# Chunk-major layout for the split activations, earlier splitting of the output weights into the freed chunks, and a new order inside the TensorE attention slot

A Trainium2 kernel in raw Bass, reviewed for correctness before it was run.

## The reference

~~~python
import jax, jax.numpy as jnp
from jax import lax
import numpy as np
D_MODEL = 1024
BATCH = 1
SEQ = 1024
DEPTH = 1
DEC_BATCH = 8
DEC_SEQ = 16
PAST_LEN = 1024
CHUNK = 64
D_MIX = D_MODEL
D_ATTN = D_MIX // 2
D_POOL = D_MIX - D_ATTN
HEAD_DIM = 64
N_Q_HEADS = D_ATTN // HEAD_DIM
N_KV_HEADS = 2
Q_PER_KV = N_Q_HEADS // N_KV_HEADS
D_KV = N_KV_HEADS * HEAD_DIM
WINDOW = 128
WIN_CHUNKS = WINDOW // CHUNK
ROPE_THETA = 10000.0
POOL_WINDOWS = (2, 4, 8, 16)
N_POOL_GROUPS = len(POOL_WINDOWS)
POOL_GROUP = D_POOL // N_POOL_GROUPS
POOL_HIST = max(POOL_WINDOWS) - 1
D_IN = D_ATTN + 2 * D_KV + D_ATTN + D_POOL + D_POOL
LN_EPS = 1e-5
DN_ALPHA = (2 * DEPTH) ** 0.25
DN_BETA = (8 * DEPTH) ** -0.25
NEG_INF = -1e30
kernel_name = "hybrid_swa_sink_pool_streaming_step"
def _layer_norm(x):
    xf = x.astype(jnp.float32)
    mu = jnp.mean(xf, axis=-1, keepdims=True)
    var = jnp.mean(jnp.square(xf - mu), axis=-1, keepdims=True)
    return (xf - mu) * lax.rsqrt(var + LN_EPS)
def _rope(t, pos):
    half = HEAD_DIM // 2
    inv = ROPE_THETA ** (-jnp.arange(half, dtype=jnp.float32) / half)
    ang = pos.astype(jnp.float32)[:, None] * inv[None, :]
    cos = jnp.cos(ang)[None, :, None, :]
    sin = jnp.sin(ang)[None, :, None, :]
    tf = t.astype(jnp.float32)
    t1, t2 = tf[..., :half], tf[..., half:]
    return jnp.concatenate([t1 * cos - t2 * sin, t2 * cos + t1 * sin], axis=-1).astype(t.dtype)
def _front(x, c, pos, w_ada, b_ada, w_in):
    B, L, _ = x.shape
    mod = jax.nn.silu(c) @ w_ada + b_ada
    shift, scale, gate = jnp.split(mod, 3, axis=-1)
    h = (_layer_norm(x) * (1.0 + scale[:, None, :].astype(jnp.float32))
         + shift[:, None, :].astype(jnp.float32)).astype(x.dtype)
    proj = h @ w_in
    cuts = np.cumsum([D_ATTN, D_KV, D_KV, D_ATTN, D_POOL])
    q, k, v, g_attn, u, g_pool = jnp.split(proj, cuts, axis=-1)
    q = _rope(q.reshape(B, L, N_Q_HEADS, HEAD_DIM), pos)
    k = _rope(k.reshape(B, L, N_KV_HEADS, HEAD_DIM), pos)
    v = v.reshape(B, L, N_KV_HEADS, HEAD_DIM)
    return q, k, v, g_attn, u, g_pool, gate
def _sink_attention(q, k, v, q_pos, k_pos, sinks):
    B, N, Lq = q.shape[:3]
    qg = q.reshape(B, N, Lq, N_KV_HEADS, Q_PER_KV, HEAD_DIM)
    s = jnp.einsum('bnqhgd,bnkhd->bnhgqk', qg, k).astype(jnp.float32) * (HEAD_DIM ** -0.5)
    dc = (q_pos // CHUNK)[:, :, None] - (k_pos // CHUNK)[:, None, :]
    mask = (k_pos[:, None, :] >= 0) & (dc >= 0) & (dc <= WIN_CHUNKS)
    s = jnp.where(mask[None, :, None, None], s, NEG_INF)
    sk = sinks.astype(jnp.float32).reshape(N_KV_HEADS, Q_PER_KV)[None, None, :, :, None, None]
    m = jnp.maximum(jnp.max(s, axis=-1, keepdims=True), sk)
    p = jnp.exp(s - m)
    p = (p / (jnp.sum(p, axis=-1, keepdims=True) + jnp.exp(sk - m))).astype(v.dtype)
    o = jnp.einsum('bnhgqk,bnkhd->bnqhgd', p, v)
    return o.reshape(B, N, Lq, D_ATTN)
def _attn_prompt(q, k, v, sinks):
    B, T = q.shape[:2]
    n_c = T // CHUNK
    qb = q.reshape(B, n_c, CHUNK, N_Q_HEADS, HEAD_DIM)
    def band(t):
        tb = t.reshape(B, n_c, CHUNK, N_KV_HEADS, HEAD_DIM)
        tp = jnp.pad(tb, ((0, 0), (WIN_CHUNKS, 0), (0, 0), (0, 0), (0, 0)))
        return jnp.concatenate([tp[:, j:j + n_c] for j in range(WIN_CHUNKS + 1)], axis=2)
    kp = jnp.arange(-WIN_CHUNKS * CHUNK, T, dtype=jnp.int32).reshape(n_c + WIN_CHUNKS, CHUNK)
    k_pos = jnp.concatenate([kp[j:j + n_c] for j in range(WIN_CHUNKS + 1)], axis=1)
    q_pos = jnp.arange(T, dtype=jnp.int32).reshape(n_c, CHUNK)
    o = _sink_attention(qb, band(k), band(v), q_pos, k_pos, sinks)
    return o.reshape(B, T, D_ATTN)
def _attn_sample(q, k_all, v_all, q_pos, k_pos, sinks):
    o = _sink_attention(q[:, None], k_all[:, None], v_all[:, None], q_pos[None], k_pos[None], sinks)
    return o[:, 0]
def _pool_mix(u, hist, pos0, w_pool, pool_scale):
    B, L, _ = u.shape
    P = hist.shape[1]
    ue = jnp.concatenate([hist, u], axis=1).astype(jnp.float32)
    cs = jnp.pad(jnp.cumsum(ue, axis=1), ((0, 0), (1, 0), (0, 0)))
    pos = pos0 + jnp.arange(L, dtype=jnp.int32)
    outs = []
    for g, w in enumerate(POOL_WINDOWS):
        sl = slice(g * POOL_GROUP, (g + 1) * POOL_GROUP)
        s = cs[:, P + 1:P + 1 + L, sl] - cs[:, P + 1 - w:P + 1 - w + L, sl]
        cnt = jnp.minimum(pos + 1, w).astype(jnp.float32)
        outs.append(s / cnt[None, :, None])
    d = (jnp.concatenate(outs, axis=-1) - u.astype(jnp.float32)).reshape(B, L, N_POOL_GROUPS, POOL_GROUP)
    z = jnp.einsum('blgc,gcd->blgd', d, w_pool.astype(jnp.float32)).reshape(B, L, D_POOL)
    return (z * pool_scale.astype(jnp.float32)).astype(u.dtype)
def _back(x, o_attn, g_attn, o_pool, g_pool, gate, w_out, ln_g, ln_b):
    mixed = jnp.concatenate([o_attn * jax.nn.silu(g_attn), o_pool * jax.nn.silu(g_pool)], axis=-1)
    y = mixed @ w_out
    r = DN_ALPHA * x + gate[:, None, :] * y
    return (_layer_norm(r) * ln_g.astype(jnp.float32) + ln_b.astype(jnp.float32)).astype(x.dtype)
def setup_inputs(seed: int = 0) -> dict:
    key = jax.random.key(seed)
    ks = jax.random.split(key, 16)
    f32 = jnp.float32
    rows = min(WINDOW, PAST_LEN)
    nrm = lambda k, s, sc: jax.random.normal(k, s, f32) * sc
    w_in = nrm(ks[7], (DEPTH, D_MODEL, D_IN), D_MODEL ** -0.5)
    v0 = D_ATTN + D_KV
    w_in = w_in.at[:, :, v0:v0 + D_KV].multiply(DN_BETA)
    return {
        "x_prompt": nrm(ks[0], (BATCH, SEQ, D_MODEL), 1.0),
        "x_sample": nrm(ks[1], (DEC_BATCH, DEC_SEQ, D_MODEL), 1.0),
        "cache_k": nrm(ks[2], (DEPTH, DEC_BATCH, rows, N_KV_HEADS, HEAD_DIM), 1.0),
        "cache_v": nrm(ks[3], (DEPTH, DEC_BATCH, rows, N_KV_HEADS, HEAD_DIM), DN_BETA),
        "state_pool": nrm(ks[4], (DEPTH, DEC_BATCH, POOL_HIST, D_POOL), 1.0),
        "c_prompt": nrm(ks[5], (BATCH, D_MODEL), 1.0),
        "c_sample": nrm(ks[6], (DEC_BATCH, D_MODEL), 1.0),
        "w_ada": nrm(ks[8], (DEPTH, D_MODEL, 3 * D_MODEL), 0.5 * D_MODEL ** -0.5),
        "b_ada": nrm(ks[9], (DEPTH, 3 * D_MODEL), 0.02),
        "w_in": w_in,
        "attn_sinks": nrm(ks[10], (DEPTH, N_Q_HEADS), 0.5),
        "w_pool": nrm(ks[11], (DEPTH, N_POOL_GROUPS, POOL_GROUP, POOL_GROUP), POOL_GROUP ** -0.5),
        "pool_scale": 1.0 + nrm(ks[12], (DEPTH, D_POOL), 0.1),
        "w_out": nrm(ks[13], (DEPTH, D_MIX, D_MODEL), DN_BETA * D_MIX ** -0.5),
        "ln_g": 1.0 + nrm(ks[14], (DEPTH, D_MODEL), 0.05),
        "ln_b": nrm(ks[15], (DEPTH, D_MODEL), 0.02),
    }
def reference(x_prompt, x_sample, cache_k, cache_v, state_pool, c_prompt, c_sample,
              w_ada, b_ada, w_in, attn_sinks, w_pool, pool_scale, w_out, ln_g, ln_b):
    T = x_prompt.shape[1]
    L = x_sample.shape[1]
    rows = cache_k.shape[2]
    pos_p = jnp.arange(T, dtype=jnp.int32)
    pos_s = PAST_LEN + jnp.arange(L, dtype=jnp.int32)
    k_pos_s = jnp.concatenate([jnp.arange(PAST_LEN - rows, PAST_LEN, dtype=jnp.int32), pos_s])
    yp, ys = x_prompt, x_sample
    nkp, nvp, nup, nks, nvs, nus = [], [], [], [], [], []
    for l in range(DEPTH):
        q, k, v, ga, u, gp, gate = _front(yp, c_prompt, pos_p, w_ada[l], b_ada[l], w_in[l])
        o_a = _attn_prompt(q, k, v, attn_sinks[l])
        hist0 = jnp.zeros((yp.shape[0], POOL_HIST, D_POOL), u.dtype)
        o_p = _pool_mix(u, hist0, 0, w_pool[l], pool_scale[l])
        yp = _back(yp, o_a, ga, o_p, gp, gate, w_out[l], ln_g[l], ln_b[l])
        nkp.append(k[:, -WINDOW:])
        nvp.append(v[:, -WINDOW:])
        nup.append(u[:, -POOL_HIST:])
        q, k, v, ga, u, gp, gate = _front(ys, c_sample, pos_s, w_ada[l], b_ada[l], w_in[l])
        k_all = jnp.concatenate([cache_k[l].astype(k.dtype), k], axis=1)
        v_all = jnp.concatenate([cache_v[l].astype(v.dtype), v], axis=1)
        o_a = _attn_sample(q, k_all, v_all, pos_s, k_pos_s, attn_sinks[l])
        hist = state_pool[l].astype(u.dtype)
        o_p = _pool_mix(u, hist, PAST_LEN, w_pool[l], pool_scale[l])
        ys = _back(ys, o_a, ga, o_p, gp, gate, w_out[l], ln_g[l], ln_b[l])
        nks.append(k_all[:, -rows:])
        nvs.append(v_all[:, -rows:])
        nus.append(jnp.concatenate([hist, u], axis=1)[:, -POOL_HIST:])
    return (yp, ys, jnp.stack(nkp), jnp.stack(nvp), jnp.stack(nup),
            jnp.stack(nks), jnp.stack(nvs), jnp.stack(nus))
_drawn_inputs = setup_inputs
def setup_inputs(seed=0):
    import zlib
    import numpy as np
    out = dict(_drawn_inputs(seed))
    spreads = {}
    factors = {'state_pool': 5.01, 'attn_sinks': 8.0, 'pool_scale': 8.0, 'ln_b': 2.869}
    for name, (base, spread) in spreads.items():
        noise = np.random.default_rng([zlib.crc32(name.encode()), seed]).standard_normal(out[name].shape)
        drawn = base * np.exp(spread * noise) if base else spread * noise
        out[name] = __import__('jax').numpy.asarray(drawn.astype(out[name].dtype))
    for name, factor in factors.items():
        out[name] = (out[name] * factor).astype(out[name].dtype)
    return out
~~~

## The kernel before

This version passed the check below.

Parts that the change does not touch are left out, as marked.

~~~python
import concourse.bass as bass
from concourse import mybir
import numpy as np
F32 = mybir.dt.float32
F32R = mybir.dt.float32r
ALU = mybir.AluOpType
ACT = mybir.ActivationFunctionType
AX = mybir.AxisListType
P = 128
D = 1024
SEQ = 1024
NSEQ = 8
LS = 16
TOK = SEQ + NSEQ * LS
KT = D // P
TILES = TOK // P
NCH = 3
CW = TOK // NCH
PW2 = SEQ - 2 * CW
HD = 64
QB = 64
NQ = 16
WIN = 128
HIST = 15
NSP = NSEQ // 2
NSTEP = NQ + NSP
ALPHA = float(2.0 ** 0.25)
EPS = 1e-5
SCALE = HD ** -0.5
UE = HIST + SEQ
UW = UE + NSEQ * (HIST + LS)
UB = (UW + 7) // 8 * 8
ADA = [0, 2, 1, 3, 4, 5]
K_BLK, V_BLK = 0, 1
GA_BLK = [2, 3, 4, 5]
Q_BLK = [6, 7, 8, 9]
GROUPS = [3, 2, 1, 0]
U_BLK = [10 + 2 * GROUPS.index(g) for g in range(4)]
GP_BLK = [11 + 2 * GROUPS.index(g) for g in range(4)]
NBLK = 18
RAW = 4
XS = 6
# ... lines 43 to 62 left out
UNITS = unit_list()
NU = len(UNITS)
BLOCK_OF = {"k": [K_BLK], "v": [V_BLK], "ga": GA_BLK, "q": Q_BLK, "u": U_BLK, "gp": GP_BLK}
# ... lines 66 to 68 left out
LAST_UNIT = {block_of(n): n for n in range(NU) if block_of(n) is not None}
FIRST_UNIT = {block_of(n): n for n in reversed(range(NU)) if block_of(n) is not None}
LAST_PROJ = max(LAST_UNIT.values())
FREED_BY_ACT = ("v", "u", "r")
# ... lines 73 to 75 left out
def count(kinds, n):
    return sum(UNITS[m][0] in kinds for m in range(n + 1))
def unit_index(kind, j, c):
    return UNITS.index((kind, j, c))
GATES = [n for n in range(NU) if UNITS[n][0] in ("ga", "gp")]
PLACES = [n for n in range(28, LAST_PROJ) if block_of(n) is not None] + [NU - 1] + [NU + m for m in range(1, 2 * TILES)]
SLOTS = {PLACES[4 * s // 3]: [s] for s in range(NSTEP + 2)}
H_ORDER = [(c, g) for pair in ((0, 1), (2, 3)) for c in range(2) for g in pair] + [(2, g) for g in range(4)]
POOL_LOW = [(0, 0), (0, 2), (1, 2), (2, 0), (2, 2)]
EARLY = 3
def low_count(c, g):
    return sum((x in POOL_LOW) == ((c, g) in POOL_LOW) for x in H_ORDER[:H_ORDER.index((c, g)) + 1])
def keys_of(i):
    if i >= NQ:
        return WIN, LS
    nk = min(i + 1, 3) * QB
    return min(nk, WIN), max(nk - WIN, 0)
def packed(i):
    return 3 <= i < NQ
OUTPUTS = [(t, 512 * half, 512) for t in range(TILES) for half in range(2)]
OUTPUTS[-1:] = [(TILES - 1, 512, 256), (TILES - 1, 768, 256)]
POOL_WO = (3, 4)
def wo_low_count(k):
    same = sum((x in POOL_WO) == (k in POOL_WO) for x in range(k + 1))
    return NBLK + same if k in POOL_WO else same
def seconds(i):
    return sum(keys_of(s)[1] > 0 for s in range(i + 1))
def hybrid_step(nc, x_all, cT_d, bT_d, w_ada, w_in, w_out, w_pool, pscale_d, sinkp_d, sinks_d, kcT, vc, kc_tail, vc_tail,
                histT, ln_g, ln_b, ident_d, sel_d, ebc_d, brow_d, cos_d, sin_d,
                y_out, kT_out, vT_out, upT_out, usT_out, kcT_out, vc_out):
    top = [nc.sbuf_base + 31 & ~31]
    def place(name, shape, dt=F32, at=None):
        size = 4
        for s in shape[1:]:
            size *= s
        if at is None:
            at = top[0]
            top[0] = (at + size + 31) & ~31
        return nc.alloc_sbuf_tensor_at(name, shape, dt, offset=at)
    def region(size):
        at = top[0]
        top[0] = (at + size + 31) & ~31
        return at
    r_h = region(2 * KT * TOK * 4)
    h_hi = place("h_hi", [P, KT, TOK], F32R, at=r_h)
    h_lo = place("h_lo", [P, KT, TOK], F32R, at=r_h + KT * TOK * 4)
    wo_hi = place("wo_hi", [P, KT, D], F32R, at=r_h)
    wo_lo = place("wo_lo", [P, KT, D], F32R, at=r_h + KT * TOK * 4)
    r_mx = region(KT * TOK * 4)
    xnT = place("xnT", [P, KT, TOK], at=r_mx)
    mixed = place("mixed", [P, KT, TOK], at=r_mx)
    r_q = region(4 * TOK * 4)
    qP = place("qP", [P, NQ, 4, QB], at=r_q)
    qS = place("qS", [P, NSEQ, 4, LS], at=r_q + NQ * 4 * QB * 4)
    xs = place("xs", [P, XS, D], at=r_q)
    wada_late = place("wada_late", [P, KT, 512], at=r_q)
    wada = [place(f"wada{i}", [P, KT, 512], at=r_h + o * TOK * 4) for i, o in enumerate((0, KT, KT // 2, KT + KT // 2))]
    r_a = top[0]
    Vc = place("Vc", [P, NQ, P])
    r_p = top[0]
    assert r_q + XS * D * 4 <= r_p
    Pb = place("Pb", [P, 2, 4, 192])
    PT1 = place("PT1", [P, 512])
    PT2 = place("PT2", [P, 512])
    vT = place("vT", [P, TOK], at=r_p)
    r_k = top[0]
    kT = place("kT", [P, TOK])
# ... lines 143 to 204 left out
    proj_ps = nc.alloc_psum_tensor("proj_ps", [P, 3, 512], F32)
    s_ps = nc.alloc_psum_tensor("s_ps", [P, 2, 512], F32)
    t_ps = nc.alloc_psum_tensor("t_ps", [P, 2, 512], F32)
    o_ps = nc.alloc_psum_tensor("o_ps", [P, 512], F32)
# ... lines 209 to 230 left out
    yb_done = sem("yb_done")
    def cols(c):
        return slice(CW * c, CW * (c + 1))
    def w_out_raw(k):
# ... lines 235 to 238 left out
    with block as block:
        @block.sync
        def _(sp):
# ... lines 242 to 268 left out
            def load_history(s):
                if s == 0:
                    sp.wait_ge(rope_done, 15)
                else:
                    sp.wait_ge(d_done, s)
                    sp.wait_ge(st_u, 32 * s)
                sp.dma_start(samples_u()[:, :, 0:HIST], histT[GROUPS[s]]).then_inc(ld_hist, 16)
            def store_u(s):
                g = GROUPS[s]
                sp.wait_ge(act_free, freed_count(unit_index("u", g, NCH - 1))[1])
                sp.dma_start(upT_out[g], uext[:, UE - HIST:UE]).then_inc(st_u, 16)
                sp.dma_start(usT_out[g], samples_u()[:, :, LS:HIST + LS]).then_inc(st_u, 16)
# ... lines 281 to 317 left out
            load_w(8)
            sp.wait_ge(rope_done, NCH)
            sp.dma_start(kT_out, kT[:, SEQ - WIN:TOK]).then_inc(st_k, 16)
            sp.wait_ge(act_free, NCH)
            sp.dma_start(vT_out, vT[:, SEQ - WIN:TOK]).then_inc(st_v, 16)
            sp.dma_start(kcT_out, kc_tail).then_inc(st_misc, 16)
            sp.dma_start(vc_out, vc_tail).then_inc(st_misc, 16)
# ... lines 325 to 347 left out
            for k in range(RAW, KT):
                load_w_out(k)
            sp.wait_ge(unit_done, LAST_PROJ + 1)
            sp.dma_start(lnG[:], ln_g.to_broadcast([P, D])).then_inc(ld_ln, 16)
            sp.dma_start(lnB[:], ln_b.to_broadcast([P, D])).then_inc(ld_ln, 16)
            sp.wait_ge(whi_done, NBLK + KT)
            sp.wait_ge(wlo_v, KT - len(POOL_WO))
            sp.wait_ge(wlo_done, NBLK + len(POOL_WO))
            for t in range(TILES):
                if t >= 2:
# ... lines 358 to 374 left out
        def _(pe):
            def ada(a, slices=range(KT)):
# ... lines 377 to 392 left out
                if slices[-1] == KT - 1:
                    mm.then_inc(ada_done, 1)
            def select(a):
                pe.wait_ge(ada_evac, a + 1)
                if a:
                    pe.wait_ge(mod_done, a)
                for m in range(4):
                    mm = pe.matmul(o_ps[:, 9 * m:9 * m + 9], part[:, a % 2, P * m:P * (m + 1)], sel[:], start=True, stop=True)
                mm.then_inc(sel_done, 1)
            def x_transpose(t):
                pe.wait_ge(xn_done, t + 1)
                if t == 0:
                    pe.wait_ge(ld_id, 48)
                for h in range(2):
                    if t:
                        pe.wait_ge(xte_hi if h else xte_lo, t)
                    for k in range(4):
                        mm = pe.transpose(t_ps[:, h, P * k:P * (k + 1)], xs[:, t % XS, P * (4 * h + k):P * (4 * h + k + 1)], ident[:])
                    mm.then_inc(xt_done, 1)
            def wait_bank(n):
                if n == EARLY:
# ... lines 414 to 417 left out
            def unit(n, slices=range(KT)):
# ... lines 419 to 422 left out
                if kind == "z":
                    pe.wait_ge(d_done, GROUPS.index(j) + 1)
                    pe.wait_ge(ld_small, 80)
                    dd = sB if j % 2 == 0 else sA
                    mm = pe.matmul(bank[:, 0:CW], wp[:, j, :], dd[:, cols(c)], start=True, stop=True)
                elif kind == "r":
                    pe.wait_ge(ld_brow, 16)
                    mm = pe.matmul(bank[:], ebc[:, j, :], part[:, c, :], start=True, stop=True)
                else:
                    b = block_of(n)
                    w = b % 2
                    if n == FIRST_UNIT[b] and slices[0] == 0:
                        pe.wait_ge(whi_done, b + 1)
                        pe.wait_ge(wlo_done, b + 1)
                    if kind == "k":
                        for k in slices:
                            if k % 2 == 0:
                                pe.wait_ge(hhi_done, H_ORDER.index((c, k // 2)) + 1)
                            pe.matmul(bank[:, 0:CW], w_hi[:, w, k, :], h_hi[:, k, cols(c)], start=(k == 0), stop=False)
                            pe.matmul(bank[:, 0:CW], w_lo[:, w, k, :], h_hi[:, k, cols(c)], start=False, stop=False)
                        for k in slices:
                            if k % 2 == 0:
                                pe.wait_ge(hlo_p if (c, k // 2) in POOL_LOW else hlo_v, low_count(c, k // 2))
                            mm = pe.matmul(bank[:, 0:CW], w_hi[:, w, k, :], h_lo[:, k, cols(c)], start=False, stop=(k == KT - 1))
                    else:
                        for k in slices:
                            hi, lo = h_hi[:, k, cols(c)], h_lo[:, k, cols(c)]
                            pe.matmul(bank[:, 0:CW], w_hi[:, w, k, :], hi, start=(k == 0), stop=False)
                            pe.matmul(bank[:, 0:CW], w_hi[:, w, k, :], lo, start=False, stop=False)
                            mm = pe.matmul(bank[:, 0:CW], w_lo[:, w, k, :], hi, start=False, stop=(k == KT - 1))
                if slices[-1] == KT - 1:
                    mm.then_inc(unit_done, 1)
            def v_transposes(m):
                pe.wait_ge(vte_done, m - 1) if m >= 2 else pe.wait_ge(xte_hi if m else xte_lo, TILES)
                if m == 0:
                    pe.wait_ge(act_free, NCH)
                for i in range(4):
                    if m < 4:
                        c = 4 * m + i
                        w = P if c < NQ - 1 else QB
                        mm = pe.transpose(t_ps[0:w, m % 2, P * i:P * (i + 1)], vT[:, QB * c:QB * c + w], ident[:])
                    else:
                        s = 4 * (m - 4) + i
                        mm = pe.transpose(t_ps[0:LS, m % 2, P * i:P * (i + 1)], vT[:, SEQ + LS * s:SEQ + LS * (s + 1)], ident[:])
                mm.then_inc(vt_done, 1)
            def scores(i):
                pe.wait_ge(rope_done, NCH + 3 * NCH + min(QB * i // CW, NCH - 1) + 1)
                if i == 0:
                    pe.wait_ge(ada_evac, 6)
# ... lines 472 to 480 left out
                for kv in range(0 if i < NQ else 2):
                    r = slice(HD * kv, HD * (kv + 1))
                    if i >= NQ:
# ... lines 484 to 486 left out
                        for e in range(2):
# ... lines 488 to 491 left out
                            mm = pe.matmul(o[:, WIN:WIN + LS], q, kT[r, t0:t0 + LS], start=True, stop=True, tile_position=(HD * kv, HD * e))
                mm.then_inc(s_done, 1)
            def p_transposes(i):
                pe.wait_ge(p_done, i + 1)
# ... lines 496 to 502 left out
                if packed(i):
                    rows = Pb[:, i % 2].rearrange("p j n -> p (j n)")
                    for m in range(6):
                        mm = pe.transpose(t_ps[:, m // 4, P * (m % 4):P * (m % 4 + 1)], rows[:, P * m:P * (m + 1)], ident[:])
                    mm.then_inc(t_done, 1)
                    return
                for j in range(4 if i < NQ else 2):
                    mm = pe.transpose(t_ps[0:k1, 0, P * j:P * (j + 1)], Pb[:, i % 2, j, 0:k1], ident[:])
                    if k2:
                        mm = pe.transpose(t_ps[0:k2, 1, P * j:P * (j + 1)], Pb[:, i % 2, j, WIN:WIN + k2], ident[:])
                mm.then_inc(t_done, 1)
            def values(i):
                pe.wait_ge(pt1_done, i + 1)
                if seconds(i):
# ... lines 517 to 520 left out
                if packed(i):
# ... lines 522 to 530 left out
                    for kv, (d, col) in enumerate(heads):
                        mm = pe.matmul(o_ps[d, P:2 * P], Vc[QB:P, i - 3, d], block[3 * kv + 1][QB:P], start=False, stop=True,
                                       tile_position=(QB, col))
                    mm.then_inc(pv_done, 1)
                    return
                for kv in range(2):
                    d = slice(HD * kv, HD * (kv + 1))
                    if i < NQ:
                        o = o_ps[d, 0:256]
                        mm = pe.matmul(o, Vc[0:k1, max(i - 2, 0), d], PT1[0:k1, 256 * kv:256 * (kv + 1)], start=True, stop=not k2,
                                       tile_position=(0, HD * kv))
                        if k2:
                            mm = pe.matmul(o, Vc[0:QB, i, d], PT2[0:QB, 256 * kv:256 * (kv + 1)], start=False, stop=True,
                                           tile_position=(0, HD * kv))
                    else:
                        sp_ = i - NQ
                        for e in range(2):
                            o = o_ps[d, HD * e:HD * (e + 1)]
                            w = slice(P * kv + HD * e, P * kv + HD * (e + 1))
                            pe.matmul(o, Vs[:, sp_, e, d], PT1[:, w], start=True, stop=False, tile_position=(0, HD * kv))
                            mm = pe.matmul(o, vnew[0:LS, 2 * sp_ + e, d], PT2[0:LS, w], start=False, stop=True, tile_position=(0, HD * kv))
                mm.then_inc(pv_done, 1)
            def slot(i):
                if 0 <= i - 1 < NSTEP:
                    p_transposes(i - 1)
                if 0 <= i - 2 < NSTEP:
                    values(i - 2)
                if i < NSTEP:
                    scores(i)
            def output(ms, k):
                for m in ms:
                    t, w0, n = OUTPUTS[m]
                    o = proj_ps[:, (NU + m) % 3, 0:n]
                    w = slice(w0, w0 + n)
                    pe.matmul(o, m_hi[:, t % 2, k, :], wo_hi[:, k, w], start=(k == 0), stop=False)
                    pe.matmul(o, m_hi[:, t % 2, k, :], wo_lo[:, k, w], start=False, stop=False)
                    mm = pe.matmul(o, m_lo[:, t % 2, k, :], wo_hi[:, k, w], start=False, stop=(k == KT - 1))
                    if k == KT - 1:
                        mm.then_inc(y_done, 1)
            low, high = range(KT // 2), range(KT // 2, KT)
            ada(0)
            x_transpose(0)
# ... lines 573 to 604 left out
            pe.wait_ge(mlo_v, 1)
            wait_bank(NU)
            wait_bank(NU + 1)
            for k in range(KT):
                pe.wait_ge(whi_done, NBLK + k + 1)
                pe.wait_ge(wlo_done if k in POOL_WO else wlo_v, wo_low_count(k))
                output((0, 1), k)
            for i in SLOTS.get(NU + 1, []):
                slot(i)
            for m in range(2, len(OUTPUTS)):
# ... lines 615 to 618 left out
                if m < 3:
                    wait_bank(NU + m)
                else:
                    pe.wait_ge(g_done, m - 2)
# ... lines 623 to 627 left out
        def _(act):
            def normalise(t):
                act.wait_ge(rstd_done, t + 1)
                act.activation(xs[:, t % XS, :], xs[:, t % XS, :], ACT.Identity, bias=nmr[:, t:t + 1], scale=rstd[:, t:t + 1]).then_inc(xn_done, 1)
            def evac_ada(a):
                act.wait_ge(ada_done, a + 1)
                if a >= 2:
                    act.wait_ge(sel_done, min(a - 1, 4))
                act.activation(part[:, a % 2, :], s_ps[:, a % 2, :], ACT.Identity, scale=0.5).then_inc(ada_evac, 1)
            def evac_xt(t):
                if 3 <= t < 6:
                    act.wait_ge(xt_done, 2 * t + 1)
                    act.activation(xnT[:, 0:4, P * t:P * (t + 1)], t_ps[:, 0, :].rearrange("p (k t) -> p k t", t=P), ACT.Copy).then_inc(xte_lo, 1)
                act.wait_ge(xt_done, 2 * t + 2)
                act.activation(xnT[:, 4:8, P * t:P * (t + 1)], t_ps[:, 1, :].rearrange("p (k t) -> p k t", t=P), ACT.Copy).then_inc(xte_hi, 1)
            def h_high(c, groups=range(4)):
                for g in groups:
                    act.wait_ge(hx_done, H_ORDER.index((c, g)) + 1)
                    act.activation(h_hi[:, 2 * g:2 * g + 2, cols(c)], xnT[:, 2 * g:2 * g + 2, cols(c)], ACT.Copy).then_inc(hhi_done, 1)
            def w_high(b):
                act.wait_ge(ld_w[b % RAW], 16 * (b // RAW + 1))
                if b >= 2:
                    act.wait_ge(unit_done, LAST_UNIT[b - 2] + 1)
                act.activation(w_hi[:, b % 2], w_raw[:, b % RAW], ACT.Copy).then_inc(whi_done, 1)
            def evac_unit(n):
                kind, j, c = UNITS[n]
                src = unit_bank(n)[:, 0:CW]
                if kind in ("k", "q", "z"):
                    return
                act.wait_ge(unit_done, n + 1)
                if kind == "v":
                    act.activation(vT[:, cols(c)], src, ACT.Copy).then_inc(act_free, 1)
                elif kind in ("ga", "gp"):
                    i = GATES.index(n)
                    if i >= 2:
                        act.wait_ge(dve_free, freed_count(GATES[i - 2])[1])
                    act.activation(th[:, i % 2, :], src, ACT.Tanh, scale=0.5).then_inc(th_done, 1)
                elif kind == "u":
# ... lines 666 to 672 left out
                    if c < 2:
                        act.activation(uext[:, HIST + CW * c:HIST + CW * (c + 1)], src, ACT.Copy).then_inc(act_free, 1)
                    else:
                        act.activation(uext[:, HIST + 2 * CW:UE], src[:, 0:PW2], ACT.Copy)
                        act.activation(uext[:, UE:UW].rearrange("p (s t) -> p s t", t=HIST + LS)[:, :, HIST:],
                                       src[:, PW2:CW].rearrange("p (s t) -> p s t", t=LS), ACT.Copy).then_inc(act_free, 1)
                else:
                    if j == 0 and c == 0:
                        act.wait_ge(d_done, 4)
                        act.wait_ge(st_u, 32 * 4)
                    act.activation(gateB[:, j, 512 * c:512 * (c + 1)], proj_ps[:, n % 3, :], ACT.Copy).then_inc(act_free, 1)
            def slot(i):
                if 0 <= i - 1 < NSTEP:
# ... lines 686 to 688 left out
                    if i >= 2:
                        act.wait_ge(pv_done, i - 1)
                    act.activation(PT1[0:k1, 0:w], t_ps[0:k1, 0, 0:w], ACT.Copy).then_inc(pt1_done, 1)
                if i < NSTEP:
                    act.wait_ge(max_done, i + 1)
# ... lines 694 to 704 left out
                    e.then_inc(exp_done, 1)
            def wo_high(k):
                act.wait_ge(ld_wo[k], 16)
                act.activation(wo_hi[:, k, :], w_out_raw(k), ACT.Copy).then_inc(whi_done, 1)
            def mixed_high(t):
                act.wait_ge(mix_done, 2 * t + 2 if t < TILES - 1 else NSTEP)
                act.wait_ge(dve_free, freed_count(unit_index("z", GROUPS[3], t // 3))[1])
                if t >= 2:
                    act.wait_ge(y_done, 2 * (t - 1))
                act.activation(m_hi[:, t % 2], mixed[:, :, P * t:P * (t + 1)], ACT.Copy).then_inc(mhi_done, 1)
            act.wait_ge(ld_c, 16)
            act.activation(thc[:], cT[:], ACT.Tanh, scale=0.5).then_inc(thc_done, 1)
# ... lines 717 to 741 left out
            evac_xt(8)
            h_high(0, (2, 3))
            h_high(1, (2, 3))
            evac_unit(1)
            h_high(2)
            evac_unit(3)
            w_high(2)
            evac_unit(5)
            w_high(3)
            after = {7: 4, 11: 5}
            for n in range(6, NU):
                b = block_of(n)
                evac_unit(n)
                if n in after:
                    evac_ada(after[n])
                if n == NU - 1:
                    for k in range(1, 6):
                        wo_high(k)
                for i in SLOTS.get(n, []):
                    slot(i)
                if b is not None and LAST_UNIT[b] == n and b + 2 < NBLK:
                    w_high(b + 2)
                if UNITS[n] == ("z", GROUPS[3], 0):
                    mixed_high(0)
                if n == LAST_PROJ:
                    wo_high(0)
            for k in range(6, KT):
                wo_high(k)
            mixed_high(1)
            for m in range(2 * TILES):
                if m % 2 == 0 and 2 <= m // 2 + 1 < TILES:
                    mixed_high(m // 2 + 1)
                for i in SLOTS.get(NU + m, []):
                    slot(i)
        @block.vector
        def _(dve):
            steps = [0]
            def link(ins):
                steps[0] += 1
                ins.then_inc(dve_step, 1)
                dve.wait_ge(dve_step, steps[0])
            def stats(t, src):
                b = t % 2
# ... lines 785 to 795 left out
            def w_low(b):
                dve.wait_ge(whi_done, b + 1)
                dve.tensor_tensor(w_lo[:, b % 2], w_raw[:, b % RAW], w_hi[:, b % 2].bitcast(F32), ALU.subtract).then_inc(wlo_done, 1)
            def evac_xt(t):
                dve.wait_ge(xt_done, 2 * t + 1)
                dve.tensor_copy(xnT[:, 0:4, P * t:P * (t + 1)], t_ps[:, 0, :].rearrange("p (k t) -> p k t", t=P)).then_inc(xte_lo, 1)
            def modulation(a):
                dve.wait_ge(sel_done, a + 1)
# ... lines 804 to 810 left out
            def h_ops(c, groups=range(4)):
# ... lines 812 to 816 left out
                for g in groups:
                    for k in (2 * g, 2 * g + 1):
                        x = xnT[:, k, CW * c:CW * c + pw]
                        last = dve.tensor_scalar(x, x, s1T[:, k, 0:1], shT[:, k, 0:1], ALU.mult, ALU.add)
                    if c < 2:
                        last.then_inc(hx_done, 1)
                if c == 2:
                    link(last)
            def h_samples(half):
                dve.wait_ge(xte_hi, TILES)
                dve.wait_ge(xte_lo, TILES)
                ks = slice(KT // 2 * half, KT // 2 * (half + 1))
                v = xnT[:, ks, SEQ:TOK].rearrange("p k (s t) -> p k s t", t=LS)
                link(dve.tensor_tensor(v, v, s1T[:, ks, 1:9].unsqueeze(3).to_broadcast([P, KT // 2, NSEQ, LS]), ALU.mult))
                dve.tensor_tensor(v, v, shT[:, ks, 1:9].unsqueeze(3).to_broadcast([P, KT // 2, NSEQ, LS]), ALU.add).then_inc(hx_done, 2)
            def h_low(c, groups):
                for g in groups:
                    dve.wait_ge(hhi_done, H_ORDER.index((c, g)) + 1)
                    w = slice(2 * g, 2 * g + 2)
                    dve.tensor_tensor(h_lo[:, w, cols(c)], xnT[:, w, cols(c)], h_hi[:, w, cols(c)].bitcast(F32), ALU.subtract).then_inc(hlo_v, 1)
            def evac_unit(n):
                kind, j, c = UNITS[n]
                src = unit_bank(n)[:, 0:CW]
                if kind in ("v", "u", "r"):
                    return
                if kind in ("k", "q"):
                    i = count(("k", "q"), n) - 1
                    if i == 0:
                        dve.wait_ge(ld_cs, 32)
                    if kind == "q" and j == 0 and c == 0:
                        dve.wait_ge(ada_done, 6)
                    dve.wait_ge(unit_done, n + 1)
                    r = i % 2
                    dve.stream_shuffle(rt1[:, r, :], src, [(m + 16) % 32 for m in range(32)])
                    dve.tensor_tensor(rt2[:, r, :], src, cosT[:, cols(c)], ALU.mult).then_inc(dve_free, 1)
                    dve.wait_ge(dve_free, freed_count(n)[1])
                    link(dve.tensor_tensor(rt1[:, r, :], rt1[:, r, :], sinT[:, cols(c)], ALU.mult))
                    if kind == "k":
                        dve.tensor_tensor(kT[:, cols(c)], rt1[:, r, :], rt2[:, r, :], ALU.add).then_inc(rope_done, 1)
                        return
                    pw = CW if c < 2 else PW2
# ... lines 858 to 864 left out
                elif kind in ("ga", "gp"):
                    i = count(("ga", "gp"), n) - 1
                    dve.wait_ge(th_done, i + 1)
                    if n == FIRST_UNIT[GA_BLK[0]]:
                        dve.wait_ge(hlo_p, len(POOL_LOW))
                        dve.wait_ge(hhi_done, 12)
                    dst = mixed[:, j if kind == "ga" else 4 + j, cols(c)]
                    dve.scalar_tensor_tensor(dst, th[:, i % 2, :], 1.0, src, ALU.add, ALU.mult).then_inc(dve_free, 1)
                else:
                    dve.wait_ge(unit_done, n + 1)
                    dve.wait_ge(dve_free, freed_count(unit_index("gp", j, c))[1])
                    dst = mixed[:, 4 + j, cols(c)]
                    dve.scalar_tensor_tensor(dst, src, psc2[:, j:j + 1], dst, ALU.mult, ALU.mult).then_inc(dve_free, 1)
            def pool_mean(g):
                w = 2 << g
                s, d = (sA, sB) if g % 2 == 0 else (sB, sA)
                dve.wait_ge(sum_done, GROUPS.index(g) + 1)
                link(dve.tensor_tensor(fix[:, 0:w - 1], s[:, HIST:HIST + w - 1], invc[:, 0:w - 1], ALU.mult))
                dve.scalar_tensor_tensor(d[:, w - 1:SEQ], s[:, HIST + w - 1:UE], 1.0 / w, uext[:, HIST + w - 1:UE], ALU.mult, ALU.subtract)
# ... lines 884 to 886 left out
                dve.scalar_tensor_tensor(d[:, SEQ:TOK].rearrange("p (s t) -> p s t", t=LS), samples(s), 1.0 / w, samples(uext),
                                         ALU.mult, ALU.subtract).then_inc(d_done, 1)
            def evac_v(m):
                dve.wait_ge(vt_done, m + 1)
# ... lines 891 to 909 left out
            def slot(i):
# ... lines 911 to 921 left out
                if i < NSTEP:
# ... lines 923 to 932 left out
                    link(dve.scalar_tensor_tensor(negm[:, b, 0:nj], mxs[:, b, 0:nj], -SCALE, sink[:, 0:nj], ALU.mult, ALU.min))
                    dve.tensor_tensor(sdl[:, b, 0:nj], negm[:, b, 0:nj], sink[:, 0:nj], ALU.subtract).then_inc(max_done, 1)
                    dve.wait_ge(exp_done, i + 1)
                    dve.wait_ge(es_done, i + 1)
# ... lines 937 to 939 left out
                    dve.tensor_tensor(p, p, rden[:, b, 0:nj].unsqueeze(2).to_broadcast([P, nj, nk]), ALU.mult).then_inc(p_done, 1)
            def wo_low(k):
                dve.wait_ge(whi_done, NBLK + k + 1)
                dve.tensor_tensor(wo_lo[:, k, :], w_out_raw(k), wo_hi[:, k, :].bitcast(F32), ALU.subtract).then_inc(wlo_v, 1)
            link(dve.memset(cpad[:], 0.0))
            dve.memset(mhalf[:], -0.5).then_inc(consts_v, 1)
# ... lines 946 to 988 left out
            for n in range(6, NU):
                if n == 9:
                    dve.wait_ge(ld_small, 16 * 5)
                    dve.tensor_scalar(psc2[:], psc[:], 0.5, None, ALU.mult)
                    dve.tensor_scalar(nsp[:], skp[:], -1.0, None, ALU.mult)
                    link(dve.tensor_scalar(nss[:], sks[:], -1.0, None, ALU.mult))
                kind, j, c = UNITS[n]
                evac_unit(n)
                if kind == "gp" and c == (NCH - 1 if j != GROUPS[3] else 0):
                    pool_mean(j)
                for m in after.get(n, []):
                    evac_v(m)
                if UNITS[n] == ("z", GROUPS[3], 0):
                    dve.wait_ge(mhi_done, 1)
                    dve.tensor_tensor(m_lo[:, 0], mixed[:, :, 0:P], m_hi[:, 0].bitcast(F32), ALU.subtract).then_inc(mlo_v, 1)
                if n >= LAST_PROJ:
                    wo_low(n - LAST_PROJ)
                for i in SLOTS.get(n, []):
                    slot(i)
            for k in range(5, KT):
                wo_low(k)
            for m, (t, w0, n) in enumerate(OUTPUTS):
                row = 0 if t < TILES - 1 else 1
                w = slice(w0, w0 + n)
                r = yr[:, t % 2, w]
                dve.wait_ge(y_done, m + 1)
                if m == 0:
                    dve.wait_ge(act_free, freed_count(unit_index("r", 1, 1))[1])
                    dve.wait_ge(whi_done, NBLK + KT)
                    dve.wait_ge(wlo_done, NBLK + len(POOL_WO))
                if t >= 2 and w0 == 0:
                    dve.wait_ge(st_y[t % 2], 16 * (t // 2))
                dve.tensor_tensor(r, proj_ps[:, (NU + m) % 3, 0:n], gateB[:, row, w], ALU.mult).then_inc(g_done, 1)
                dve.wait_ge(g_done, m + 1)
                dve.wait_ge(ld_xf[t % 2], 16 * (t // 2 + 1))
                dve.scalar_tensor_tensor(r, xf[:, t % 2, w], ALPHA, r, ALU.mult, ALU.add).then_inc(r_done, 1)
# ... lines 1025 to 1042 left out
        def _(pool):
            steps = [0]
            def link(ins):
                steps[0] += 1
                ins.then_inc(pool_step, 1)
                pool.wait_ge(pool_step, steps[0])
            def inv_std(t):
                pool.wait_ge(stats_done, t + 1)
                power = pool.tensor_tensor(rstd[:, t:t + 1], veps[:, t:t + 1], mhalf[:], ALU.pow)
                if t < TILES:
                    link(power)
                    power = pool.tensor_tensor(nmr[:, t:t + 1], nmu[:, t:t + 1], rstd[:, t:t + 1], ALU.mult)
                power.then_inc(rstd_done, 1)
            def w_low(b):
                pool.wait_ge(whi_done, b + 1)
                pool.tensor_tensor(w_lo[:, b % 2], w_raw[:, b % RAW], w_hi[:, b % 2].bitcast(F32), ALU.subtract).then_inc(wlo_done, 1)
            def h_low(c, groups):
                for g in groups:
                    pool.wait_ge(hhi_done, H_ORDER.index((c, g)) + 1)
                    w = slice(2 * g, 2 * g + 2)
                    pool.tensor_tensor(h_lo[:, w, cols(c)], xnT[:, w, cols(c)], h_hi[:, w, cols(c)].bitcast(F32), ALU.subtract).then_inc(hlo_p, 1)
            def window_sums(s, part):
                g = GROUPS[s]
                if s == 0 and part == 0:
                    pool.wait_ge(rope_done, 15)
                    link(pool.memset(uext[:, 0:HIST], 0.0))
                pool.wait_ge(act_free, freed_count(unit_index("u", g, 1 + part))[1])
                if part:
                    pool.wait_ge(ld_hist, 16 * (s + 1))
                elif s:
                    pool.wait_ge(unit_done, unit_index("z", GROUPS[s - 1], NCH - 1) + 1)
                src, lag = uext, 1
                for m in range(g + 1):
                    dst = sA if m % 2 == 0 else sB
                    end = HIST + 2 * CW - (lag - 1)
                    a, b = (end, UW) if part else (2 * lag - 1, end)
                    ins = pool.tensor_tensor(dst[:, a:b], src[:, a:b], src[:, a - lag:b - lag], ALU.add)
                    if m < g or not part:
                        link(ins)
                    src, lag = dst, 2 * lag
                if part:
                    ins.then_inc(sum_done, 1)
            pool.wait_ge(consts_v, 1)
            inv_std(0)
            inv_std(1)
# ... lines 1088 to 1107 left out
            for k in POOL_WO:
                pool.wait_ge(whi_done, NBLK + k + 1)
                pool.tensor_tensor(wo_lo[:, k, :], w_out_raw(k), wo_hi[:, k, :].bitcast(F32), ALU.subtract).then_inc(wlo_done, 1)
            for t in range(TILES):
                if t + 1 < TILES:
                    pool.wait_ge(mhi_done, t + 2)
                    pool.tensor_tensor(m_lo[:, (t + 1) % 2], mixed[:, :, P * (t + 1):P * (t + 2)], m_hi[:, (t + 1) % 2].bitcast(F32),
                                       ALU.subtract).then_inc(mlo_p, 1)
                inv_std(TILES + t)
def head_dims():
# ... lines 1118 to 1127 left out
def tables():
    pos = np.concatenate([np.arange(SEQ), np.tile(1024 + np.arange(LS), NSEQ)]).astype(np.float32)
# ... lines 1130 to 1147 left out
def kernel(x_prompt, x_sample, cache_k, cache_v, state_pool, c_prompt, c_sample, w_ada, b_ada, w_in, attn_sinks, w_pool,
# ... lines 1149 to 1151 left out
    A = np.asarray
# ... lines 1153 to 1159 left out
    arrays = {
# ... lines 1161 to 1169 left out
        "sinks_d": np.tile(np.repeat(sinks.reshape(2, 4).T, LS, axis=0), (2, 1)),
# ... lines 1171 to 1187 left out
    args = {n: nc.dram_tensor(n, a.shape, mybir.dt.from_np(a.dtype), kind="ExternalInput").ap() for n, a in arrays.items()}
    args.update({n: nc.dram_tensor(n, s, F32, kind="ExternalOutput").ap() for n, s in outs.items()})
# ... lines 1190 to 1202 left out
~~~

## The change

The split activations `h_hi` and `h_lo` are stored chunk by chunk, so that three rows of the split output weights fit exactly over one chunk. Each group of `w_out` rows can then be split as soon as the last projection of that chunk has been read, instead of after the last projection of all. ScalarE and VectorE take their rows from the tables `WO_ACT` and `WO_AFTER`, with rows 3 and 4 still left to GpSimd. In each attention slot, TensorE now does the value products of step i-2 before the transposes of step i-1.

~~~diff
--- before.py
+++ after.py
@@ -94,8 +94,11 @@
     return 3 <= i < NQ
 OUTPUTS = [(t, 512 * half, 512) for t in range(TILES) for half in range(2)]
 OUTPUTS[-1:] = [(TILES - 1, 512, 256), (TILES - 1, 768, 256)]
 POOL_WO = (3, 4)
+WO_AFTER = {unit_index("gp", GROUPS[3], 0): range(0, 3), unit_index("gp", GROUPS[3], 1): range(3, 6), LAST_PROJ: range(6, KT)}
+WO_ACT = {unit_index("gp", GROUPS[3], 0): range(0, 3), unit_index("r", 1, 1): range(3, 6), LAST_PROJ: range(6, KT)}
+assert max(WO_AFTER) == LAST_PROJ and 3 * KT * CW == KT * TOK and 3 * D == KT * CW
 def wo_low_count(k):
     same = sum((x in POOL_WO) == (k in POOL_WO) for x in range(k + 1))
     return NBLK + same if k in POOL_WO else same
 def seconds(i):
@@ -116,10 +119,10 @@
         at = top[0]
         top[0] = (at + size + 31) & ~31
         return at
     r_h = region(2 * KT * TOK * 4)
-    h_hi = place("h_hi", [P, KT, TOK], F32R, at=r_h)
-    h_lo = place("h_lo", [P, KT, TOK], F32R, at=r_h + KT * TOK * 4)
+    h_hi = place("h_hi", [P, NCH, KT, CW], F32R, at=r_h)
+    h_lo = place("h_lo", [P, NCH, KT, CW], F32R, at=r_h + KT * TOK * 4)
     wo_hi = place("wo_hi", [P, KT, D], F32R, at=r_h)
     wo_lo = place("wo_lo", [P, KT, D], F32R, at=r_h + KT * TOK * 4)
     r_mx = region(KT * TOK * 4)
     xnT = place("xnT", [P, KT, TOK], at=r_mx)
@@ -437,17 +440,17 @@
                     if kind == "k":
                         for k in slices:
                             if k % 2 == 0:
                                 pe.wait_ge(hhi_done, H_ORDER.index((c, k // 2)) + 1)
-                            pe.matmul(bank[:, 0:CW], w_hi[:, w, k, :], h_hi[:, k, cols(c)], start=(k == 0), stop=False)
-                            pe.matmul(bank[:, 0:CW], w_lo[:, w, k, :], h_hi[:, k, cols(c)], start=False, stop=False)
+                            pe.matmul(bank[:, 0:CW], w_hi[:, w, k, :], h_hi[:, c, k, :], start=(k == 0), stop=False)
+                            pe.matmul(bank[:, 0:CW], w_lo[:, w, k, :], h_hi[:, c, k, :], start=False, stop=False)
                         for k in slices:
                             if k % 2 == 0:
                                 pe.wait_ge(hlo_p if (c, k // 2) in POOL_LOW else hlo_v, low_count(c, k // 2))
-                            mm = pe.matmul(bank[:, 0:CW], w_hi[:, w, k, :], h_lo[:, k, cols(c)], start=False, stop=(k == KT - 1))
+                            mm = pe.matmul(bank[:, 0:CW], w_hi[:, w, k, :], h_lo[:, c, k, :], start=False, stop=(k == KT - 1))
                     else:
                         for k in slices:
-                            hi, lo = h_hi[:, k, cols(c)], h_lo[:, k, cols(c)]
+                            hi, lo = h_hi[:, c, k, :], h_lo[:, c, k, :]
                             pe.matmul(bank[:, 0:CW], w_hi[:, w, k, :], hi, start=(k == 0), stop=False)
                             pe.matmul(bank[:, 0:CW], w_hi[:, w, k, :], lo, start=False, stop=False)
                             mm = pe.matmul(bank[:, 0:CW], w_lo[:, w, k, :], hi, start=False, stop=(k == KT - 1))
                 if slices[-1] == KT - 1:
@@ -550,12 +553,12 @@
                             pe.matmul(o, Vs[:, sp_, e, d], PT1[:, w], start=True, stop=False, tile_position=(0, HD * kv))
                             mm = pe.matmul(o, vnew[0:LS, 2 * sp_ + e, d], PT2[0:LS, w], start=False, stop=True, tile_position=(0, HD * kv))
                 mm.then_inc(pv_done, 1)
             def slot(i):
+                if 0 <= i - 2 < NSTEP:
+                    values(i - 2)
                 if 0 <= i - 1 < NSTEP:
                     p_transposes(i - 1)
-                if 0 <= i - 2 < NSTEP:
-                    values(i - 2)
                 if i < NSTEP:
                     scores(i)
             def output(ms, k):
                 for m in ms:
@@ -642,9 +645,9 @@
                 act.activation(xnT[:, 4:8, P * t:P * (t + 1)], t_ps[:, 1, :].rearrange("p (k t) -> p k t", t=P), ACT.Copy).then_inc(xte_hi, 1)
             def h_high(c, groups=range(4)):
                 for g in groups:
                     act.wait_ge(hx_done, H_ORDER.index((c, g)) + 1)
-                    act.activation(h_hi[:, 2 * g:2 * g + 2, cols(c)], xnT[:, 2 * g:2 * g + 2, cols(c)], ACT.Copy).then_inc(hhi_done, 1)
+                    act.activation(h_hi[:, c, 2 * g:2 * g + 2, :], xnT[:, 2 * g:2 * g + 2, cols(c)], ACT.Copy).then_inc(hhi_done, 1)
             def w_high(b):
                 act.wait_ge(ld_w[b % RAW], 16 * (b // RAW + 1))
                 if b >= 2:
                     act.wait_ge(unit_done, LAST_UNIT[b - 2] + 1)
@@ -753,21 +756,16 @@
                 b = block_of(n)
                 evac_unit(n)
                 if n in after:
                     evac_ada(after[n])
-                if n == NU - 1:
-                    for k in range(1, 6):
-                        wo_high(k)
                 for i in SLOTS.get(n, []):
                     slot(i)
                 if b is not None and LAST_UNIT[b] == n and b + 2 < NBLK:
                     w_high(b + 2)
                 if UNITS[n] == ("z", GROUPS[3], 0):
                     mixed_high(0)
-                if n == LAST_PROJ:
-                    wo_high(0)
-            for k in range(6, KT):
-                wo_high(k)
+                for k in WO_ACT.get(n, []):
+                    wo_high(k)
             mixed_high(1)
             for m in range(2 * TILES):
                 if m % 2 == 0 and 2 <= m // 2 + 1 < TILES:
                     mixed_high(m // 2 + 1)
@@ -832,9 +830,9 @@
             def h_low(c, groups):
                 for g in groups:
                     dve.wait_ge(hhi_done, H_ORDER.index((c, g)) + 1)
                     w = slice(2 * g, 2 * g + 2)
-                    dve.tensor_tensor(h_lo[:, w, cols(c)], xnT[:, w, cols(c)], h_hi[:, w, cols(c)].bitcast(F32), ALU.subtract).then_inc(hlo_v, 1)
+                    dve.tensor_tensor(h_lo[:, c, w, :], xnT[:, w, cols(c)], h_hi[:, c, w, :].bitcast(F32), ALU.subtract).then_inc(hlo_v, 1)
             def evac_unit(n):
                 kind, j, c = UNITS[n]
                 src = unit_bank(n)[:, 0:CW]
                 if kind in ("v", "u", "r"):
@@ -1000,14 +998,13 @@
                     evac_v(m)
                 if UNITS[n] == ("z", GROUPS[3], 0):
                     dve.wait_ge(mhi_done, 1)
                     dve.tensor_tensor(m_lo[:, 0], mixed[:, :, 0:P], m_hi[:, 0].bitcast(F32), ALU.subtract).then_inc(mlo_v, 1)
-                if n >= LAST_PROJ:
-                    wo_low(n - LAST_PROJ)
+                for k in WO_AFTER.get(n, []):
+                    if k not in POOL_WO:
+                        wo_low(k)
                 for i in SLOTS.get(n, []):
                     slot(i)
-            for k in range(5, KT):
-                wo_low(k)
             for m, (t, w0, n) in enumerate(OUTPUTS):
                 row = 0 if t < TILES - 1 else 1
                 w = slice(w0, w0 + n)
                 r = yr[:, t % 2, w]
@@ -1059,9 +1056,9 @@
             def h_low(c, groups):
                 for g in groups:
                     pool.wait_ge(hhi_done, H_ORDER.index((c, g)) + 1)
                     w = slice(2 * g, 2 * g + 2)
-                    pool.tensor_tensor(h_lo[:, w, cols(c)], xnT[:, w, cols(c)], h_hi[:, w, cols(c)].bitcast(F32), ALU.subtract).then_inc(hlo_p, 1)
+                    pool.tensor_tensor(h_lo[:, c, w, :], xnT[:, w, cols(c)], h_hi[:, c, w, :].bitcast(F32), ALU.subtract).then_inc(hlo_p, 1)
             def window_sums(s, part):
                 g = GROUPS[s]
                 if s == 0 and part == 0:
                     pool.wait_ge(rope_done, 15)
~~~

## The check

The check is the build for the chip, then a run in the instruction-level simulator with its race detector on. The run must end, and the outputs must be finite and agree with the reference within bounds. The ways it can end:

A. it passes
B. a data race: two accesses to the same memory (SBUF, PSUM or DRAM) that nothing orders, a PSUM bank conflict among them
C. a semaphore race: a wait that different increments can meet, or an increment or clear that is not ordered with a wait and can change what the wait sees
D. deadlock or hang: instructions wait on each other for ever, whether the build finds the cycle, the simulator stops, or the run times out
E. NaN or inf turns up in an output or on the way
F. wrong values: finite, but they differ from the reference by more than the check allows
G. a read of memory that was never written or still holds another tile's data, or an access out of bounds
H. the build refuses the kernel: no space, an operand or instruction that the hardware rules do not allow, or a check of the builder such as low-precision accumulation
I. the chip stops the program with an error

## The review, before the run

**Layout.** `h_hi` is now `[P, NCH, KT, CW]`, 3·8·384·4 = 36864 bytes, the same size as before. A `wo_hi` row is 4096 bytes and a chunk is 12288 bytes. Rows 0–2, 3–5 and 6–7 therefore lie in chunks 0, 1 and 2. Every visible use of `h_hi` and `h_lo` was changed to the new index order. Safe.

**Overlay with `wada`.** The buffers start at 0 and 18432 within each half. Groups 0 and 1 of chunks 0 and 1 now write [0, 6144) and [12288, 18432), still below the second buffer. Groups 2 and 3 and all of chunk 2 come after the later modulation, through `hx_done` and `hhi_done`. Safe.

**Overwriting h.** At `("gp", 0, 0)` ScalarE has waited `unit_done` for that unit, the last reader of chunk 0. `wo_low` follows through `whi_done`. At `("r", 1, 1)` the same holds for chunk 1 only if that unit comes after `("gp", 0, 1)`. The unit list is not shown. If r came first, `wo_high(3..5)` would overwrite data that TensorE still needs.

**Counts.** `whi_done` still gains 8 in row order. `wlo_v` gains 6 (rows 0, 1, 2, 5, 6, 7). `wlo_done` gains 2 from GpSimd. These match the waits of SP and TensorE.

**TensorE slot order.** `values(i-2)` needs `pt1_done` from ScalarE's slot i-1, which is already issued. The PT1 copy of step i-1 waits `pv_done` i-1, which is now produced earlier. No cycle is visible. Some waits are hidden, so a small doubt about `o_ps` reuse remains.

**Program order of ScalarE against VectorE: the place to trust least.** In one trip, ScalarE runs `slot(i)` and only then `for k in WO_ACT.get(n, [])`. VectorE runs `for k in WO_AFTER.get(n, [])` and only then `slot(i)`. The two slots depend on each other: ScalarE waits `max_done, i + 1`, which VectorE's `slot(i)` raises. A slot at a `WO_AFTER` unit is therefore dangerous.

Which units have slots:
- There are 54 projection units. The first 28 units are all projections, since z and r come later.
- `PLACES` thus starts with 54 − 28 − 1 = 25 projections, indices 0–24, followed by `NU - 1` at index 25.
- With blocks in order, index 23 is `("gp", 0, 0)` and index 24 is `("gp", 0, 1)`.
- `4 * s // 3` skips 23 (17 gives 22) and hits 24 at s = 18. So `("gp", 0, 0)` has no slot, and `("gp", 0, 1)` has slot 18.

At `("gp", 0, 1)`:
- VectorE evacuates the gate and reaches `wo_low(5)`, since rows 3 and 4 belong to GpSimd. It waits `whi_done` ≥ 18 + 6 = 24.
- ScalarE has raised `whi_done` to 18 + 3 = 21. Rows 3–5 are scheduled at `("r", 1, 1)`, a later trip. In its current trip it enters `slot(18)` and waits `max_done` ≥ 19.
- VectorE raises `max_done` to 19 only in `slot(18)`, behind `wo_low(5)`.

VectorE waits for ScalarE's later work and ScalarE waits for VectorE's. TensorE then runs out of banks and GpSimd waits on `whi_done`, so nothing breaks the cycle.

The old code avoided this. `LAST_PROJ` and the unit after it have no slot, and at `NU - 1` ScalarE issued `wo_high(1..5)` before its slot. The new `LAST_PROJ` entry is still safe, and so is the `("gp", 0, 0)` entry. If the last block ran its chunks in another order, with `("gp", 0, 0)` at index 24, the same inversion would block on row 0.

**Numerics.** The split arithmetic is unchanged, and TensorE's order of accumulation within a unit is the same.

The remaining doubt is the hidden unit order. If r precedes `("gp", 0, 1)`, the failure is a race instead.

A 8%, B 9%, C 1%, D 77%, E 1%, F 2%, G 1%, H 1%, I 0%.

Forecast: D

## The result

The version deadlocked.

~~~text
DeadlockException: Deadlock detected!
simulate(): machine quiescent with 20 timeline(s) still parked — deadlock:
  core 0 I-2423: parked on SemWait { wait: SyncWait { sync_type: semaphore, id: 162, ant_name: Some("act_free"), wait_mode: sem_ge_imm, wait_value: Some(16), wait_reg: None }, receive_overhead_ns: 12 }
  core 0 I-266: parked on SemWait { wait: SyncWait { sync_type: semaphore, id: 149, ant_name: Some("unit_done"), wait_mode: sem_ge_imm, wait_value: Some(68), wait_reg: None }, receive_overhead_ns: 0 }
  core 0 I-3473: parked on SemWait { wait: SyncWait { sync_type: semaphore, id: 178, ant_name: Some("max_done"), wait_mode: sem_ge_imm, wait_value: Some(19), wait_reg: None }, receive_overhead_ns: 4 }
  core 0 I-4280: parked on SemWait { wait: SyncWait { sync_type: semaphore, id: 161, ant_name: Some("whi_done"), wait_mode: sem_ge_imm, wait_value: Some(24), wait_reg: None }, receive_overhead_ns: 7 }
  core 0 I-4282: parked on DeviceAcquire { device: Engine { engine: DVE, component: WAIT_STAGE }, role: OTHER, parts: DeviceParts { mask: 65535, mode: 0 } }
  core 0 I-4283: parked on DeviceAcquire { device: Engine { engine: DVE, component: WAIT_STAGE }, role: OTHER, parts: DeviceParts { mask: 65535, mode: 0 } }
  core 0 I-4285: parked on DeviceAcquire { device: Engine { engine: DVE, component: WAIT_STAGE }, role: OTHER, parts: DeviceParts { mask: 65535, mode: 0 } }
  core 0 I-4717: parked on SemWait { wait: SyncWait { sync_type: semaphore, id: 161, ant_name: Some("whi_done"), wait_mode: sem_ge_imm, wait_value: Some(22), wait_reg: None }, receive_overhead_ns: 35 }
  core 0 I-4719: parked on DeviceAcquire { device: Engine { engine: Pool, component: WAIT_STAGE }, role: OTHER, parts: DeviceParts { mask: 65535, mode: 0 } }
  core 0 I-4721: parked on DeviceAcquire { device: Engine { engine: Pool, component: WAIT_STAGE }, role: OTHER, parts: DeviceParts { mask: 65535, mode: 0 } }
  core 0 I-4723: parked on DeviceAcquire { device: Engine { engine: Pool, component: WAIT_STAGE }, role: OTHER, parts: DeviceParts { mask: 65535, mode: 0 } }
  core 0 I-4725: parked on DeviceAcquire { device: Engine { engine: Pool, component: WAIT_STAGE }, role: OTHER, parts: DeviceParts { mask: 65535, mode: 0 } }
  core 0 I-4727: parked on DeviceAcquire { device: Engine { engine: Pool, component: WAIT_STAGE }, role: OTHER, parts: DeviceParts { mask: 65535, mode: 0 } }
  core 0 I-4729: parked on DeviceAcquire { device: Engine { engine: Pool, component: WAIT_STAGE }, role: OTHER, parts: DeviceParts { mask: 65535, mode: 0 } }
[cut]
~~~

## The repair

A later version passed the same check. Against the failing version:

~~~diff
--- before.py
+++ after.py
@@ -89,20 +89,19 @@
     if i >= NQ:
         return WIN, LS
     nk = min(i + 1, 3) * QB
     return min(nk, WIN), max(nk - WIN, 0)
 def packed(i):
     return 3 <= i < NQ
 OUTPUTS = [(t, 512 * half, 512) for t in range(TILES) for half in range(2)]
 OUTPUTS[-1:] = [(TILES - 1, 512, 256), (TILES - 1, 768, 256)]
 POOL_WO = (3, 4)
-WO_AFTER = {unit_index("gp", GROUPS[3], 0): range(0, 3), unit_index("gp", GROUPS[3], 1): range(3, 6), LAST_PROJ: range(6, KT)}
-WO_ACT = {unit_index("gp", GROUPS[3], 0): range(0, 3), unit_index("r", 1, 1): range(3, 6), LAST_PROJ: range(6, KT)}
+WO_AFTER = {unit_index("gp", GROUPS[3], 0): range(0, 3), unit_index("r", 1, 1): range(3, 6), LAST_PROJ: range(6, KT)}
 assert max(WO_AFTER) == LAST_PROJ and 3 * KT * CW == KT * TOK and 3 * D == KT * CW
 def wo_low_count(k):
     same = sum((x in POOL_WO) == (k in POOL_WO) for x in range(k + 1))
     return NBLK + same if k in POOL_WO else same
 def seconds(i):
     return sum(keys_of(s)[1] > 0 for s in range(i + 1))
 def hybrid_step(nc, x_all, cT_d, bT_d, w_ada, w_in, w_out, w_pool, pscale_d, sinkp_d, sinks_d, kcT, vc, kc_tail, vc_tail,
                 histT, ln_g, ln_b, ident_d, sel_d, ebc_d, brow_d, cos_d, sin_d,
                 y_out, kT_out, vT_out, upT_out, usT_out, kcT_out, vc_out):
@@ -757,19 +756,19 @@
                 evac_unit(n)
                 if n in after:
                     evac_ada(after[n])
                 for i in SLOTS.get(n, []):
                     slot(i)
                 if b is not None and LAST_UNIT[b] == n and b + 2 < NBLK:
                     w_high(b + 2)
                 if UNITS[n] == ("z", GROUPS[3], 0):
                     mixed_high(0)
-                for k in WO_ACT.get(n, []):
+                for k in WO_AFTER.get(n, []):
                     wo_high(k)
             mixed_high(1)
             for m in range(2 * TILES):
                 if m % 2 == 0 and 2 <= m // 2 + 1 < TILES:
                     mixed_high(m // 2 + 1)
                 for i in SLOTS.get(NU + m, []):
                     slot(i)
         @block.vector
         def _(dve):
~~~

## Which parts matter

Each of these was run through the same check:

- only the part of the repair at lines 766 to 766 (from `for k in WO_ACT.get(n, []):`) of the failing version: deadlocked, as before

## Why

**The fault.** The lines that cause it are the `WO_AFTER` entry `unit_index("gp", GROUPS[3], 1): range(3, 6)` and the position of its loop in VectorE's block. `WO_ACT` gives the same rows to ScalarE at `unit_index("r", 1, 1)`, which is a later trip.

**Code order.** In VectorE's trip for `("gp", 0, 1)`, the loop `for k in WO_AFTER.get(n, []):` stands before `slot(i)`. On ScalarE, `slot(i)` of that trip stands before the `WO_ACT` loop of the trip for `("r", 1, 1)`. `SLOTS` puts slot 18 at `("gp", 0, 1)`. This placement assumes that the projections run in block order, since the unit list is left out.

**The cycle.**
- VectorE skips rows 3 and 4 (`if k not in POOL_WO`) and reaches `wo_low(5)`. It waits for `whi_done` at `NBLK + k + 1` = 18 + 5 + 1 = 24. Its `slot(18)` is behind this wait.
- ScalarE has issued 18 `w_high` and `wo_high(0..2)`, so `whi_done` is 21. It is in `slot(18)` at `act.wait_ge(max_done, i + 1)`, which is 19. Its `wo_high(3..5)` is behind this wait.
- VectorE holds `max_done` 19 and ScalarE holds `whi_done` 24, each behind its own wait.

**The message.** It shows `max_done` parked at 19 and `whi_done` parked at 24, with later DVE work queued behind. A third wait, `whi_done` at 22 = 18 + 3 + 1, is GpSimd's row 3. VectorE had passed the wait of 21 for row 2, and 22 was not reached, so the count stood at exactly 21. ScalarE had therefore not reached the `("r", 1, 1)` rows.

The other two waits are consequences. `unit_done` 68 matches SP's `LAST_PROJ + 1`, if `LAST_PROJ` is 67. `act_free` 16 is one more than the 3 v units and 12 u units, so it needs the first r evacuation. It is probably a TensorE bank wait, on a line left out above.

**The repair.** The line that cures it changes the `WO_AFTER` key for `range(3, 6)` to `unit_index("r", 1, 1)`. VectorE then runs `slot(18)` before its wait for row 5 and raises `max_done` to 19, so ScalarE can go on to issue `wo_high(3..5)`, which meets that wait. No slot can sit at the r unit: `PLACES` takes only units with a block, apart from `NU - 1`, and `BLOCK_OF` has no r. The assertion `max(WO_AFTER) == LAST_PROJ` also puts the unit before `LAST_PROJ`. This removes the cycle and does not merely silence the check.

Deleting `WO_ACT` and renaming the ScalarE loop is a merger of two equal tables, because `WO_ACT` already held the repaired entries. The run of the rename alone deadlocked. It moves ScalarE's rows 3–5 to `("gp", 0, 1)`, but there they still come after ScalarE's `slot(18)`, while VectorE's `wo_low(5)` still comes before its own. Changing the one key and keeping `WO_ACT` should therefore be enough (not run). Swapping VectorE's two loops in the failing version might also remove this cycle (not run).

The chunk-major layout and the new order in TensorE's slot are still in the repaired version, which passed, so they are not the cause.

**Not settled.** The left-out unit list would confirm the placement of slot 18 directly. The message does not name the engine of the `SemWait` lines; the owners follow from the values and the code.

## On a chip

It would very probably hang on a chip too (not run there). VectorE and ScalarE each run their own program in order, and both waits can be met only by instructions behind the other's wait, so the execution would end in a timeout; the Trainium skill's "Debugging Trainium Hangs" page lists an unsatisfiable set of semaphore waits as a cause of hangs.

## The review in hindsight

The review was right, and named the same two waits as the tool, `whi_done` ≥ 24 and `max_done` ≥ 19. The deciding step was comparing the order inside one trip on the two engines: "ScalarE runs `slot(i)` and only then `for k in WO_ACT.get(n, [])`. VectorE runs `for k in WO_AFTER.get(n, [])` and only then `slot(i)`."

The second step was counting which units carry a slot, by `PLACES` and `4 * s // 3`. That showed `("gp", 0, 0)` to be free and `("gp", 0, 1)` to hold slot 18, so the inversion could bite at the second entry only. The remark that "TensorE then runs out of banks" fits the `act_free` 16 wait in the message.

The count assumed "blocks in order", and it said so. The doubt that r might precede `("gp", 0, 1)` could not be closed from the lines printed. The run closes it: a count of exactly 21 means that ScalarE had not issued rows 3–5 when it parked in slot 18.

## What to carry to other kernels

When a producer's step and a consumer's step are scheduled from separate tables, write down both engines' program order for every trip that either table names, with every other handshake between the two engines in that trip. A wait that is moved ahead of a step which the producer needs before it can raise the awaited count makes a cycle, even if all counts of increments agree at the end. Putting both steps on the same trip is not enough: the run with one shared table and the old key still deadlocked, because the slot stood before the row's step on ScalarE and after it on VectorE.
